# A change to a kernel

A Trainium2 kernel in raw Bass. Each change is traced through the code before it is run; then its result is given, and at the end why.

## The inputs

From the reference program:

~~~python
D_MODEL = 1024
BATCH = 1
SEQ = 512
DEPTH = 2
DEC_BATCH = 8
DEC_SEQ = 8
PAST_LEN = 4096
PAGE_SIZE = 128
N_EVEN = (DEPTH + 1) // 2
N_ODD = DEPTH // 2
MIX_W = D_MODEL
GROUP_W = MIX_W // 2
H_A = 4
DK_A = GROUP_W // H_A
DV_A = GROUP_W // H_A
CONV_W = 4
CHUNK_A = 64
HD_B = 64
H_B = GROUP_W // HD_B
LR_W = 64
LR_A = 64
LR_G = 128
GN_EPS = 64e-5
H_C = 4
DV_C = GROUP_W // H_C
DK_C = DV_C // 2
LR_GK = 16
GLA_NORM = 16.0
CHUNK_C = 16
H_D = 4
DV_D = GROUP_W // H_D
DK_D = DV_D // 2
CHUNK_D = 64
D_FF = ((8 * D_MODEL // 3 + 255) // 256) * 256
N_MOD = 9
EPS = 1e-6
QK_A = H_A * DK_A
V_A = H_A * DV_A
A_WIDTHS = (QK_A, QK_A, V_A, H_A, H_A, V_A)
V_B = H_B * HD_B
B_WIDTHS = (V_B, V_B, V_B, LR_W, LR_A, LR_G)
QK_C = H_C * DK_C
V_C = H_C * DV_C
C_WIDTHS = (QK_C, QK_C, V_C, LR_GK, V_C)
QK_D = H_D * DK_D
V_D = H_D * DV_D
D_WIDTHS = (QK_D, QK_D, V_D, H_D, H_D, V_D)
P_A = sum(A_WIDTHS)
P_B = sum(B_WIDTHS)
P_C = sum(C_WIDTHS)
P_D = sum(D_WIDTHS)
P_EVEN = P_A + P_B
~~~

The reference program's inputs, by name, type and shape:

~~~text
x_prompt: float32 [1, 512, 1024]
x_sample: float32 [8, 8, 1024]
c_prompt: float32 [1, 1024]
c_sample: float32 [8, 1024]
state_xbuf_even: float32 [1, 8, 3, 1024]
state_delta: float32 [1, 8, 4, 128, 128]
state_rwkv: float32 [1, 8, 8, 64, 64]
state_gla: float32 [1, 8, 4, 64, 128]
state_mlstm_c: float32 [1, 8, 4, 64, 128]
state_mlstm_n: float32 [1, 8, 4, 64]
state_mlstm_m: float32 [1, 8, 4]
w_mod: float32 [2, 1024, 9216]
b_mod: float32 [2, 9216]
norm_gain: float32 [2, 3, 1024]
final_gain: float32 [1024]
w_ffn_gate: float32 [2, 2, 1024, 2816]
w_ffn_up: float32 [2, 2, 1024, 2816]
w_ffn_down: float32 [2, 2, 2816, 1024]
w_in_even: float32 [1, 1024, 3848]
w_out_even: float32 [1, 1024, 1024]
conv_w: float32 [1, 4, 1536]
a_log: float32 [1, 4]
dt_bias: float32 [1, 4]
gain_a: float32 [1, 128]
mu_b: float32 [1, 1792]
w0_b: float32 [1, 512]
w_w2: float32 [1, 64, 512]
a0_b: float32 [1, 512]
w_a2: float32 [1, 64, 512]
w_g2: float32 [1, 128, 512]
k_k: float32 [1, 512]
k_a: float32 [1, 512]
r_k: float32 [1, 8, 64]
lnx_gain: float32 [1, 512]
lnx_bias: float32 [1, 512]
w_in_odd: float32 [1, 1024, 3096]
w_out_odd: float32 [1, 1024, 1024]
w_gk2: float32 [1, 16, 256]
b_gk: float32 [1, 256]
gain_c: float32 [1, 128]
b_i: float32 [1, 4]
b_f: float32 [1, 4]
gain_d: float32 [1, 128]
~~~

## The kernel

This version passes the check below. Parts that the changes do not touch are left out, as marked.

~~~python
import concourse.bass as bass
from concourse import mybir
F32 = mybir.dt.float32
F32R = mybir.dt.float32r
ACT = mybir.ActivationFunctionType
ALU = mybir.AluOpType
P = 128
D = 1024
KT = D // P
TP = 512
NSEQ = 8
TS = 8
# ... lines 13 to 22 left out
MT = 3 * KT
# ... lines 24 to 41 left out
WORK = 24736
ARENA = WORK - KT * T
# ... lines 44 to 46 left out
class Phase:
    def __init__(self, nc):
        self.nc, self.sems = nc, {}
    def sem(self, name):
        if name not in self.sems:
            self.sems[name] = self.nc.alloc_semaphore(f"{name}_{self.nc.next_id()}")
        return self.sems[name]
# ... lines 54 to 65 left out
class Modulation:
    def __init__(self, k, s, sublayer, slots, by_vector, group=0, tiles=(0, MT), banks=(6, 7)):
        self.k, self.sublayer, self.slot, self.tiles, self.banks = k, sublayer, slots, tiles, banks
        self.landed = [s.sem(f"mod{group}_landed{b}") for b in range(len(slots))]
        self.done, self.copied, self.turned, self.biased, self.finished = (
            s.sem(f"mod{group}_{n}") for n in ("done", "copied", "turned", "biased", "finished"))
        self.parts = len(banks)
        self.steps = KT * self.parts
        self.per = (tiles[1] - tiles[0]) // (4 * self.parts)
        self.by_vector = by_vector[:, 0:self.parts * self.per * P]
        self.has_scale, self.has_gate = tiles[0] == 0, tiles[1] == MT
        self.all = self.has_scale + self.has_gate
        if sublayer == 0:
            self.source = k.io["w_mod_first"][0:2 * KT] if self.has_scale else k.io["w_mod_first"][2 * KT:3 * KT]
        else:
            self.source = k.io["w_mod"][(sublayer - 1) * self.steps:sublayer * self.steps]
# ... lines 82 to 88 left out
        kt, part, slot = step // self.parts, step % self.parts, step % slots
# ... lines 90 to 139 left out
EDGES, EDGES_EVEN, EDGES_WIDE = (0, 288, 576), (0, 300, 576), (0, 300, 600)
# ... lines 141 to 154 left out
class Unit:
    def __init__(self, stage, m, sides, nth):
        self.stage, self.kind, self.m, self.sides, self.nth = stage, stage.kind, m, sides, nth
        self.pieces, self.seven = [], None
    def cols(self):
        return slice(self.stage.edges[self.sides[0]], self.stage.edges[self.sides[-1] + 1])
class Stage:
    def __init__(self, kind, sublayer, edges, source=None):
        self.kind, self.sublayer, self.edges, self.source = kind, sublayer, edges, source
        self.units, self.of = [], {}
        n = TILES[kind]
        self.row = EVEN_ROW if kind == "proj_even" else \
            [(m + {"up": UP_FIRST, "proj_odd": NARROW}.get(kind, 0)) % n for m in range(n)]
    def earlier(self, u, back):
        at = self.row.index(u.m) - back
        return max(self.of[self.row[at], a].nth for a in u.sides) + 1 if at >= 0 else 0
    def ended(self, back):
        return self.of[self.row[-1 - back], 0].nth + 1
    def sevens(self):
        return [u for u in self.units if u.seven is not None]
    @property
    def first(self):
        return self.units[0].pieces[0][0]
    @property
    def last(self):
        return self.units[-1].pieces[-1][0]
    def side_first(self, a):
        return next(u.pieces[0][0] for u in self.units if a in u.sides)
    def side_last(self, a):
        return [u.pieces[-1][0] for u in self.units if a in u.sides][-1]
# ... lines 185 to 191 left out
class Piece:
    def __init__(self, u, raw, ready, place, free_behind, nth_split):
        self.u, self.raw, self.ready, self.place = u, raw, ready, place
        self.free_behind, self.nth_split = free_behind, nth_split
        self.width = raw.shape[1] if raw is not None else 0
class Load:
    def __init__(self, src, to, landed, piece):
        self.src, self.to, self.landed, self.piece = src, to, landed, piece
        self.freed = []
class SevenProducts:
    def __init__(self, k, s, stage, norm, number):
        self.k, self.stage, self.norm = k, stage, norm
        self.number, self.split = number, 4 * number
        rotated = 2 * (PLAIN % 2)
        self.pairs = [(b + rotated) % 4 for b in range(4)]
        low = lambda t: k.low_r[:, t * T:(t + 2) * T].rearrange("p (k t) -> p k t", k=KT // 2)
        lower, upper = slice(0, KT // 2), slice(KT // 2, KT)
        b11, b21, b12, b22 = (norm.temp[a][:, half] for a in range(2) for half in (lower, upper))
        self.b11, self.b21, self.b12, self.b22 = b11, b21, b12, b22
        self.mixed = {"t3": b22, "t1": b12, "t2": b11, "t4": b21}
        self.high = {"t2": low(10), "t3": low(14), "t1": low(18), "t4": norm.high[1][:, lower]}
        self.low = {"t2": low(12), "t3": low(16), "t1": low(20), "t4": norm.low[1][:, lower]}
        self.order = ("t3", "t1", "t2", "t4")
# ... lines 215 to 219 left out
        done = self.split + self.order.index(name)
# ... lines 221 to 244 left out
class Norm:
    def __init__(self, k, s, number, stage, after, mod):
        self.k, self.stage, self.after, self.mod_of = k, stage, after, mod
        self.even = stage.kind == "proj_even"
        self.summed, self.rooted, self.inverse = (s.sem(f"n{number}_{n}") for n in ("summed", "rooted", "inverse"))
        self.scaled, self.high_done, self.low_done = (
            [s.sem(f"n{number}_{n}{a}") for a in range(2)] for n in ("scaled", "high", "low"))
        self.edges = after.edges if after else EDGES
        self.mod = k.mods[stage.sublayer % 2].rearrange("p (m s) -> p m s", s=NC)
        tiled = lambda v: v.rearrange("p (k t) -> p k t", k=KT)
        temp, high = tiled(k.big_buf[:, 0:KT * T]), tiled(k.h_r)
        low = tiled(k.h_low_ff if stage.kind == "up" else k.low_r[:, 0:KT * T])
        e = stage.edges
        self.temp = [temp[:, :, e[a]:e[a + 1]] for a in range(2)] if not self.even else \
            [temp[:, :, 0:e[1]], tiled(k.big_buf[:, 2 * KT * T:2 * KT * T + KT * (e[2] - e[1])])]
        self.high = [high[:, :, e[a]:e[a + 1]] for a in range(2)]
        self.low = [low[:, :, e[a]:e[a + 1]] for a in range(2)] if not self.even else \
            [low[:, :, 0:e[1]], tiled(k.low_r[:, KT * T:KT * (T + e[2] - e[1])])]
        self.prompt = (0, self.edges[1], TP)
        n = self.in_one = TP - self.edges[1]
        s1 = self.temp[1][:, :, n:].rearrange("p k (s t) -> p k s t", s=NSEQ)
        self.padded, self.samples = s1, s1[:, :, :, PAD:] if self.even else s1
        if self.even:
            self.xbuf_loaded, self.padding, self.last_rows = s.sem("xbuf_loaded"), s.sem("padding"), s.sem("last_rows")
            self.xbuf_stored, self.x_kept = s.sem("xbuf_stored"), s.sem("x_kept")
# ... lines 270 to 294 left out
        for kt in range(KT):
# ... lines 296 to 334 left out
        for kt in range(KT + 1):
# ... lines 336 to 354 left out
class Final:
    def __init__(self, k, s, after):
        self.k, self.after, self.edges = k, after, after.edges
        self.summed, self.rooted, self.inverse, self.scaled, self.stored = (
            s.sem(f"final_{n}") for n in ("summed", "rooted", "inverse", "scaled", "stored"))
# ... lines 360 to 374 left out
        for kt in range(KT):
# ... lines 376 to 379 left out
    def store(self, sp, a):
        lo, hi = self.edges[a], self.edges[a + 1]
        for half in range(2):
            sp.wait_ge(self.scaled, a * KT + (half + 1) * KT // 2)
            tiles = slice(half * KT // 2, (half + 1) * KT // 2)
            sp.dma_start(self.k.io["y_out"][:, tiles, lo:hi],
                         self.k.big_buf[:, 0:KT * T].rearrange("p (k t) -> p k t", t=T)[:, tiles, lo:hi])\
                .then_inc(self.stored, 16)
# ... lines 388 to 395 left out
class Schedule:
    def __init__(self, phase, **steps):
        self.count = {e: {n: i + 1 for i, n in enumerate(names)} for e, names in steps.items()}
        for e, names in steps.items():
            assert len(set(names)) == len(names), (e, [n for n in names if names.count(n) > 1])
        self.sems = {e: phase.sem(f"{e}_steps") for e in steps}
        self.said = {e: 0 for e in steps}
# ... lines 403 to 408 left out
class OddGates:
    def __init__(self, k, s, stage, mod):
        self.k, self.stage, self.mod = k, stage, mod
        at = lambda t, n=1: k.arena[:, LOW + t * T:LOW + (t + n) * T]
        row = lambda ap: ap[0:4, 0:T]
        spare = k.consts[:, 3 * D + T:3 * D + 2 * T]
        self.x, self.soft_x = k.arena[:, 6 * D:6 * D + 2 * T], at(11, 2)
        self.col_rows, self.resets16, self.resets = at(13), at(14), at(15)
        self.lf, self.soft, self.fsum = row(at(16)), row(at(17)), row(at(18))
        self.lfm = self.e_row = self.soft
        self.ig, self.fg, self.m = row(k.big_buf[:, 29 * T:30 * T]), row(spare), row(k.square)
        self.igm = self.floor = self.fg
        small = 6 * D + 2 * T
        self.before, self.m0, self.bound, self.m_last = (
            k.arena[0:4, small + 8 * i:small + 8 * i + w] for i, w in enumerate((NCH, NSEQ, NSEQ, NSEQ)))
        self.w2 = k.gated[0:16, 0:2 * P]
        self.narrow = k.big_buf[:, NARROW * T:(NARROW + 1) * T]
        self.q = Schedule(s, pe=["gk0", "gk1", "cols"],
                          act=["soft_f", "ends_m", "ends_e", "soft_x", "cols"],
                          dve=["gates", "fg", "ig", "clear", "lf0", "lf", "fsum", "lfm", "bound1", "bound2", "igm", "cut_f",
                               "cut_i", "m", "floor", "m_last", "a", "before0", "before", "fm", "w_p", "w_s", "e_p", "e_s",
                               "x0", "x1", "s1", "s2", "b0", "b1", "b16_0", "b16_1"])
        self.loaded, self.stored, self.filled, self.abs_f, self.exp_f, self.abs_x, self.exp_x = (
            s.sem(f"gates_{n}") for n in ("loaded", "stored", "filled", "abs_f", "exp_f", "abs_x", "exp_x"))
# ... lines 433 to 435 left out
    def store(self, sp):
        sp.wait_ge(*self.q.after("dve", "m_last"))
        sp.dma_start(self.k.io["mm_p_out"], self.m[:, TP - 1:TP]).then_inc(self.stored, 16)
        sp.dma_start(self.k.io["mm_s_out"], self.m_last).then_inc(self.stored, 16)
        sp.wait_ge(self.stored, 32)
    def constants(self, pool):
# ... lines 442 to 448 left out
        did, after = self.q.did, self.q.after
# ... lines 450 to 469 left out
        did, after = self.q.did, self.q.after
# ... lines 471 to 477 left out
        did, after = self.q.did, self.q.after
# ... lines 479 to 482 left out
        did, after = self.q.did, self.q.after
# ... lines 484 to 500 left out
        did, after = self.q.did, self.q.after
# ... lines 502 to 510 left out
        did, after = self.q.did, self.q.after
# ... lines 512 to 534 left out
        did, after = self.q.did, self.q.after
# ... lines 536 to 560 left out
        did, after = self.q.did, self.q.after
# ... lines 562 to 574 left out
class EvenGates:
    def __init__(self, k, s, stage, mod):
        self.k, self.stage, self.mod = k, stage, mod
        self.big = lambda t, n=1: k.big_buf[:, t * T:(t + n) * T]
        self.part = lambda i: self.big(Z_A + i)
        self.decay = lambda i: self.big(V_A + i)
        self.w2, self.packs = lora_weights(k), [k.arena[:, LOW + 8 * T + 5440 + 64 * i:LOW + 8 * T + 5504 + 64 * i] for i in range(2)]
        self.resets = k.consts[:, 3 * D + T:3 * D + 2 * T]
        self.roots = [k.square[0:8], k.arena[0:8, 6 * D + T:6 * D + 2 * T]]
        self.softp, self.rows_b = self.big(Z_A + 3)[0:4], self.big(Z_A + 2)[0:4]
        self.order = [even_tile(m) for m in EVEN_STAGED if even_tile(m) < Z_A or even_tile(m) in (LR_B, G_B)]
        self.rate = k.arena[0:4, 6 * D + 2 * T:6 * D + 2 * T + 1]
        self.q = Schedule(s, pe=[f"w{i}" for i in range(4)] + [f"sums{g}" for g in range(3)]
                          + [f"spread{i}" for i in range(8)] + ["cols"],
                          act=["sig_w0", "sig_w1", "sig_w2", "squares0", "sig_w3", "squares1", "root0", "squares2", "root1",
                               "abs", "exp", "ln", "exp_a_log", "beta", "exp_to_end", "cols", "exp_gc"],
                          dve=[x for i in range(4) for x in (f"w{i}", f"lc{i}")] + ["inverse0", "inverse1"]
                          + [f"unit{i}" for i in range(4)] + ["rows_b", "rows_clear", "relu", "unit4"]
                          + ["softplus", "g", "gc", "to_end_p", "to_end_s", "unit5", "unit6", "unit7", "beta_gc"])
        self.loaded, self.filled, self.shaped, self.finished_tiles = (
            s.sem(f"even_{n}") for n in ("loaded", "filled", "shaped", "finished_tiles"))
    def load(self, sp):
        sp.dma_start(self.w2, self.k.io["w_wa2"].rearrange("p (i f) -> p i f", i=4)).then_inc(self.loaded, 16)
    def constants(self, pool):
# ... lines 599 to 621 left out
    def rank(self, pe, i):
        k = self.k
        if i == 0:
            pe.wait_ge(self.loaded, 16)
            pe.wait_ge(self.mod.finished, self.mod.all)
# ... lines 627 to 672 left out
    def finish_tile(self, act, tile, tile_done, count):
# ... lines 674 to 677 left out
        act.wait_ge(tile_done, count)
# ... lines 679 to 683 left out
    def squares(self, act, g):
        if g == 0:
            act.wait_ge(self.mod.finished, self.mod.all)
# ... lines 687 to 698 left out
        did, after = self.q.did, self.q.after
        rows, dt_bias = self.k.rows, self.k.par("dt_bias")
# ... lines 701 to 713 left out
        k, did, after = self.k, self.q.did, self.q.after
# ... lines 715 to 743 left out
        did, after, rows = self.q.did, self.q.after, self.k.rows
# ... lines 745 to 754 left out
        did, after, rows, softp = self.q.did, self.q.after, self.k.rows, self.softp
# ... lines 756 to 782 left out
class EarlyWeights:
    def __init__(self, k, name):
        self.k, self.name, self.count = k, name, 2
        self.landed = [k.nc.alloc_semaphore(f"{name}_landed{b}") for b in range(self.count)]
# ... lines 787 to 798 stand in the diff
        + [[k.ring_r[:, (1 + part) * D:(2 + part) * D] for part in range(2)]]
    silu = [k.arena[:, 6 * D + b * T:6 * D + (b + 1) * T] for b in range(2)]
# ... lines 801 to 812 left out
    with nc.cleanup_on_exit():
        s = Phase(nc)
        landed = (early.landed if early else []) + [s.sem(f"w_landed{b}") for b in range(early.count if early else 0, RAW)]
        high_done, low_done, piece_done = (s.sem(n) for n in ("w_high_done", "w_low_done", "piece_done"))
        silu_done, act_done, act_high_done, act_low_done = (
            s.sem(n) for n in ("silu_done", "act_done", "act_high_done", "act_low_done"))
        sample_done, taken, squared, added = (s.sem(n) for n in ("sample_done", "taken", "squared", "added"))
        staged, tile_done, chain, evacuated = (s.sem(n) for n in ("staged", "tile_done", "chain", "evacuated"))
        source_high, source_low = s.sem("source_high"), s.sem("source_low")
        loaded, sig_ready, cs_ready, base_ready = (s.sem(n) for n in ("loaded", "sig_ready", "cs_ready", "base_ready"))
        x_loaded, params_loaded = s.sem("x_loaded"), s.sem("params_loaded")
        first_squared, first_added, cleared = s.sem("first_squared"), s.sem("first_added"), s.sem("cleared")
        gated_out = s.sem("gated_out")
        tokens_shifted, tokens_mixed, tokens_high, tokens_low, weights_mixed = (
            s.sem(n) for n in ("tokens_shifted", "tokens_mixed", "tokens_high", "tokens_low", "weights_mixed"))
        product_done, part_copied, part_added, late_high, late_low = (
            s.sem(n) for n in ("product_done", "part_copied", "part_added", "late_high", "late_low"))
# ... lines 830 to 856 left out
        for number, stage in enumerate(stages):
            kind = "res" if stage.kind in TAIL_SKEW else stage.kind
            for m, sides in order_of(stage, begin or number > 0):
# ... lines 860 to 869 left out
                elif stage.kind == "up" and stage.row.index(m) >= PLAIN:
                    u.seven = n = len(sevens)
                    sevens.append(u)
                    gate, up = (load_of(src) for src, _, _ in sources)
# ... lines 874 to 924 left out
        odd = [stage for stage in stages if stage.kind == "proj_odd"]
# ... lines 926 to 933 left out
        def emptied(engine, stage, m, sides):
            u = max((stage.of[m, a] for a in sides), key=lambda v: v.nth)
            if u in by_act:
                engine.wait_ge(gated_out, by_act.index(u) + 1)
            else:
                engine.wait_ge(evacuated, by_dve.index(u) + 1)
# ... lines 940 to 943 left out
        def silu_freed(engine, u):
            before = u.nth if u.nth and up_units[u.nth - 1].seven is not None else u.nth - 1
            if before > 0:
                engine.wait_ge(act_done, before)
# ... lines 948 to 990 left out
        with nc.Block() as block:
# ... lines 992 to 1053 left out
            def _(pool):
# ... lines 1055 to 1063 left out
                for number, stage in enumerate(stages):
                    if stage.kind == "up":
                        if number:
                            pool.wait_ge(piece_done, stage.first)
                        for u in stage.sevens():
                            n = u.seven
                            gate, up = u.gate.to, u.up.to
# ... lines 1071 to 1103 left out
            def _(pe):
# ... lines 1105 to 1155 left out
                for u in units:
# ... lines 1157 to 1182 left out
                    for piece in u.pieces:
# ... lines 1184 to 1188 left out
                        for kt in range(lo, hi):
# ... lines 1190 to 1192 left out
                            if u.kind == "down" and u.m == 0:
                                up = up_before[stage]
# ... lines 1195 to 1254 left out
            def background(program):
# ... lines 1256 to 1259 left out
                for done_stage, norm in after_norm.items():
                    consumer = norm.stage if isinstance(norm, Norm) else None
                    for a in range(2):
                        begins = done_stage.side_last(a) + 2
                        ends_at = consumer.side_first(a) if consumer else begins
                        count = 11 if a == 0 else 14
# ... lines 1266 to 1445 left out
            def _(dve):
# ... lines 1447 to 1492 left out
                def hidden_low(up, kt):
                    at = hidden(kt)
                    dve.wait_ge(late_high, late_count(up, kt))
                    split_low(dve, k.big_buf[:, at], k.low_r[:, at], k.big_r[:, at]).then_inc(late_low, 1)
                def add(u):
# ... lines 1498 to 1502 left out
                    if begin and u is stages[1].units[0]:
                        dve.wait_ge(first_gate.finished, 1)
# ... lines 1505 to 1571 left out
                if begin:
# ... lines 1573 to 1580 left out
                    for a in range(2):
                        norms[stages[0]].reciprocal(dve, a)
                    dve.wait_ge(params_loaded, 16)
                    first_mod.finish(dve)
                    scales = [norms[stages[0]].dve(dve, a) for a in range(2)]
# ... lines 1586 to 1590 left out
                    advance(scales[1], 1)
                if stages[0].source:
                    if early:
# ... lines 1594 to 1599 stand in the diff
                            low(0)
                    low(1)
                behind = background(lambda norm, a: norm.dve(dve, a) if norm.after else scales[a])
                for i in range(total + 1):
# ... lines 1604 to 1606 left out
                    if u and u.kind == "up":
# ... lines 1608 to 1634 left out
                    for stage in stages:
                        if stage.kind == "proj_even" and i == stage.first:
                            for b in range(STAGES):
                                last = dve.memset(staging[b][:, 0:PAD], 0.0)
                            last.then_inc(cleared, 1)
# ... lines 1640 to 1677 left out
def finish_even(k, constants):
# ... lines 1679 to 1689 left out
    with nc.cleanup_on_exit():
        s = Phase(nc)
        ranked, spread_out, rated, sloped, shifted, united, multiplied = (
            s.sem(n) for n in ("ranked", "spread_out", "rated", "sloped", "shifted", "united", "multiplied"))
        with nc.Block() as block:
            @block.sync
            def _(sp):
                sp.wait_ge(constants.landed, 32)
# ... lines 1698 to 1741 left out
def carve(region, at=0):
    def take(n):
        nonlocal at
        at += n
        assert at <= region.shape[-1], (at, region.shape)
        return region[:, at - n:at]
# ... lines 1748 to 1750 left out
def even_prompt_orders():
# ... lines 1752 to 1760 left out
    for c in range(NCH):
# ... lines 1762 to 1768 left out
        act += at(c, each("C1", "CT1") + each("B2", "BT2") + each("C3") + ["RVt"] + each("Y16") + ["RBt"] + each("Y32")
                  + two("RW")) + ahead(["E", "exp_ref", "exp_E", "DT", "eR", "D"]) + at(c, ["RKt"])
        act += at(c, each("Y64") + each("PZ64")) + ahead(["off_1", "off_2"]) + at(c, ["U"]) + ahead(["off_0"]) \
            + at(c, ["O", "RY"])
        dve += at(c, ["Rq", "Kq", "KQD"] + each("P1") + two("rbm") + each("P2") + two("kam") + each("P3") + two("krm")
                  + each("T16") + ["VB", "KD"] + each("PZ16") + ["S0s", "W1", "W2"] + each("T32"))
# ... lines 1775 to 1780 left out
def even_prompt_release(job):
# ... lines 1782 to 1785 left out
              "o": "O", "ry": "RY"}
    by_dve = {"kk": "M0", "mt": "mtm", "kq": "KQD", "rb": "rbm", "ka": "kam", "kr": "krm", "vt": "VB",
# ... lines 1788 to 1794 stand in the diff
    H, Q = 4 * n, 4 * BLOCK
# ... lines 1796 to 1802 stand in the diff
    full = [new() for _ in G]
# ... lines 1804 to 1810 stand in the diff
    blocks = (top, bottom)
    def half_of(g):
        return bottom if g == 1 else top
    def diagonal(g):
        return v4(A[0])[:, :, 0:BLOCK] if g == 0 else v4(A[g])
    with nc.cleanup_on_exit():
# ... lines 1817 to 1823 stand in the diff
            return k.big_buf[:, t * T:(t + count) * T].rearrange("p (h t) -> p h t", t=T)[:, :, c * CH:c * CH + n]
        def htokens(t, c):
# ... lines 1826 to 1828 left out
            return lambda w: v[:, :, None].to_broadcast([P, 4, w])
        with nc.Block() as block:
# ... lines 1831 to 1840 stand in the diff
                pool.memset(RS, 0.0).then_inc(zeroed, 1)
                pool.wait_ge(zeroed, 2)
                for g in G:
                    pool.memset(v4(full[g], bottom)[:, :, 0:BLOCK], 0.0).then_inc(zeroed, 1)
                pool.wait_ge(zeroed, 2 + len(G))
                for c in chunks:
# ... lines 1847 to 1857 left out
                    pool.tensor_tensor(v4(qg), tokens(Q_A, c), v4(eR2[c % 2]), ALU.mult)\
# ... lines 1859 to 1862 left out
            def _(pe):
                def claim(job, c):
                    i = number[f"{job}@{c}"]
                    if i >= 8:
                        earlier, _, of = pe_steps[i - 8].partition("@")
                        engine, step = even_prompt_release(earlier)
                        pe.wait_ge(*after(engine, step, of))
# ... lines 1870 to 1946 left out
                for c in chunks:
# ... lines 1948 to 1984 left out
                    if c == 0:
                        pe.wait_ge(zeroed, 2 + len(G))
# ... lines 1987 to 2008 left out
                    pe.wait_ge(*after("dve", "S0s", c))
# ... lines 2010 to 2165 left out
            def _(dve):
# ... lines 2167 to 2199 left out
                def weighted(c):
                    dve.wait_ge(*after("act", "exp_E", c))
                    tt(htokens(NEG_KK, c), htokens(NEG_KK, c), E(c)[:, :, 0:n], ALU.mult).then_inc(*did("Aq", c))
                    tt(htokens(KK_A, c), htokens(KK_A, c), v4(En), ALU.mult).then_inc(*did("Bq", c))
                def delta_lower(c):
# ... lines 2205 to 2209 left out
                    tt(v4(Dm), v4(Dm), col(c, ROW_BETA)(n), ALU.mult).then_inc(*did("M1", c))
# ... lines 2211 to 2228 left out
                for c in chunks:
# ... lines 2230 to 2233 left out
                    tt(v4(Kq), tokens(K_B, c), v4(En), ALU.mult).then_inc(*did("Kq", c))
                    dve.wait_ge(*after("pe", "kq", c))
                    dve.wait_ge(*after("act", "DT", c))
                    tt(KQD, bank("kq", c), DT, ALU.mult).then_inc(*did("KQD", c))
# ... lines 2238 to 2257 left out
                    if c == 0:
                        dve.wait_ge(zeroed, 2 + len(G))
                    else:
                        dve.wait_ge(*after("dve", "RSn", c - 1))
                    tt(v4(S0s), v4(RS), eref2[c % 2].rearrange("p (t i) -> p t i", t=4).to_broadcast([P, 4, 64]), ALU.mult)\
                        .then_inc(*did("S0s", c))
# ... lines 2264 to 2289 left out
                    tt(v4(S), v4(S), last, ALU.mult).then_inc(*did("S1", c))
                    dve.wait_ge(*after("dve", "S1", c))
                    tt(S, S, bank("s", c), ALU.add).then_inc(*did("S3", c))
                    dve.wait_ge(*after("pe", "rs", c))
                    tt(S0s, S0s, bank("rs", c)[:, 0:256], ALU.add).then_inc(*did("RS1", c))
                    dve.wait_ge(*after("dve", "RS1", c))
                    tt(v4(RS), v4(S0s), E(c)[:, :, n:n + 1].to_broadcast([P, 4, 64]), ALU.mult).then_inc(*did("RSn", c))
class TokenRoots:
    def __init__(self, k, s, take):
        self.units, self.sample_units = 8 * NCH, 8
        self.spread = take(4 * NCH * P)[0:self.units]
        self.pack = {x: take(64) for x in "ay"}
        self.roots = {x: take(P)[0:self.units] for x in "ay"}
        self.inverses = {x: take(P)[0:self.units] for x in "ay"}
        self.sample_roots = {x: take(64)[0:self.sample_units] for x in "ay"}
        self.sample_inverses = {x: take(64)[0:self.sample_units] for x in "ay"}
        self.filled, self.ready = s.sem("roots_filled"), s.sem("roots_ready")
    def constants(self, pool):
# ... lines 2308 to 2354 left out
def even_tail_orders():
# ... lines 2356 to 2361 left out
    act = ["E", "exp_E", "DT", "D", "eR", "sqa", "RVB", "RKt", "sqy0", "sqy1", "C", "roota", "sqy2", "sqy3", "B2",
           "KO", "RKO", "RW", "U", "RU", "rooty", "bb0", "bb1", "bb2", "bb3", "sqa_s", "sqy_s", "roota_s", "rooty_s"]
    dve = ["Et", "Eref", "d", "dU", "dL", "Aq", "Rq", "Bq", "Kq", "rk0", "M0", "M1", "KQD", "ctr0", "ctr1", "mtka", "mm",
           "rbkr", "mtA", "P0", "VB", "KD", "k_copy", "QG", "ctr2", "ctr3", "rk1", "rk2", "rk3", "CT", "bv0", "P1", "bv1",
           "bv2", "inva", "P2", "bv3", "na0", "na1", "W1", "W2", "na2", "na3"] + each("outa") \
        + ["Uw", "invy", "bv_s", "O_0", "O_1", "RY", "ny0", "aff0", "outy0", "ny1", "aff1", "outy1", "ctr_s",
           "ny2", "aff2", "outy2", "inva_s", "S0a", "S0b", "S1a", "S1b", "ny3", "aff3", "outy3", "na_s", "outa_s",
           "invy_s", "S2a", "S2b", "S3a", "S3b", "ny_s", "gain_s", "aff_s", "outy_s", "RS0", "RS1", "RS2", "RS3"]
    pool = ["RVw", "Sg0", "Sg1", "Sg2", "Sg3", "bias_s", "RUw", "RSd0", "RSd1", "RSd2", "RSd3"]
    return pe, act, dve, pool
def even_tail_release(job):
# ... lines 2373 to 2380 left out
        return "dve", by_dve[job]
    name, t = job[:-1], job[-1]
# ... lines 2383 to 2389 stand in the diff
    take = carve(k.work[:, 0:WORK - 4 * T])
    AR, BK, KQg, B0, C, CT, B2, VB, W, KO, RKO = (take(w) for w in (512, 512, 512, 384, 384, 384, 384, 256, 256, 512, 512))
    Pt, BK_masked, RBKR = take(384), take(640), take(512)
    BT, KA = BK_masked[:, 0:384], BK_masked[:, 384:640]
    RB, KR = RBKR[:, 0:256], RBKR[:, 256:512]
    DT, Dm, KQD, eR = take(128), take(128), take(128), take(256)
# ... lines 2396 to 2402 stand in the diff
    half = lambda g: slice(64 * g, 64 * g + 64)
    big_p = lambda t: k.big_buf[:, t * T:t * T + TP]
    h_p = lambda t: k.h[:, t * T:t * T + TP]
    big_s = lambda t, count=4: k.big_buf[:, t * T:(t + count) * T].rearrange("p (h t) -> p h t", t=T)[:, :, TP:T]
# ... lines 2407 to 2410 left out
    RVs, RUs = lambda t: RVw[:, t * 512:(t + 1) * 512], sq_y
# ... lines 2412 to 2416 left out
    over = lambda mask, count: mask[:, None, :].to_broadcast([P, count, 64])
    heads = [(t, g, 2 * t + g) for t in range(2) for g in range(2)]
    pairs = [(t, g) for t in range(4) for g in range(2)]
    with nc.cleanup_on_exit():
        ph = Phase(nc)
        roots = TokenRoots(k, ph, take)
# ... lines 2423 to 2429 stand in the diff
            def _(sp):
                sp.dma_start(S, k.io["delta_in"]).then_inc(states_in, 16)
                sp.dma_start(RS, k.io["rwkv_in"]).then_inc(states_in, 16)
                sp.dma_start(w2, k.io["w_g2"]).then_inc(loaded, 16)
                sp.wait_ge(*after("dve", "RY"))
                sp.wait_ge(*after("pool", "Sg3"))
# ... lines 2436 to 2446 stand in the diff
                did = lambda nm: sched.did("pool", nm)
                own = k.half("own8")[:, 0:NSEQ, None]
                def by_sequence(step, out, source):
                    for t in range(4):
                        last = tt(out(t).rearrange("p (q v) -> p q v", q=NSEQ),
                                  source[:, None, t * 64:(t + 1) * 64].to_broadcast([P, NSEQ, 64]),
                                  own.to_broadcast([P, NSEQ, 64]), ALU.mult)
                    last.then_inc(*did(step))
                roots.constants(pool)
                pool.wait_ge(*after("act", "RVB"))
                by_sequence("RVw", RVs, Vt)
                pool.wait_ge(*after("act", "eR"))
                pool.wait_ge(*after("pe", "ko"))
                for h in range(4):
                    Sh = S[:, h * 1024:(h + 1) * 1024].rearrange("p (s v) -> p s v", s=NSEQ)
# ... lines 2462 to 2468 left out
                for t in range(4):
                    Rt = RS[:, t * 512:(t + 1) * 512].rearrange("p (s v) -> p s v", s=NSEQ)
                    pool.wait_ge(*after("dve", f"RS{t}"))
                    tt(Rt, Rt, E4[:, t, :, TS:TS + 1].to_broadcast([P, NSEQ, 64]), ALU.mult).then_inc(*did(f"RSd{t}"))
            @block.tensor
            def _(pe):
# ... lines 2475 to 2580 left out
                pe.wait_ge(states_in, 32)
# ... lines 2582 to 2654 left out
                pe.wait_ge(loaded, 16)
# ... lines 2656 to 2666 left out
                pe.wait_ge(*after("dve", "Uw"))
# ... lines 2668 to 2695 left out
            def _(act):
# ... lines 2697 to 2705 left out
                act.activation(En.rearrange("p (b i) -> p b i", i=TS), e9[:, :, 1:], ACT.Exp, scale=-1.0).then_inc(*did("E"))
# ... lines 2707 to 2709 left out
                act.activation(DT, DT, ACT.Exp).then_inc(*did("DT"))
                act.wait_ge(*after("dve", "dL"))
                act.activation(Dm, Dm, ACT.Exp, scale=-1.0).then_inc(*did("D"))
# ... lines 2713 to 2720 left out
                act.wait_ge(*after("pe", "suma"))
                roots.root(act, "a", bank("suma"), k.eps[:, 0:1], 1.0 / P).then_inc(*did("roota"))
# ... lines 2723 to 2728 stand in the diff
                copy("U", "u", U)
                copy("RU", "ru", RU)
# ... lines 2731 to 2745 left out
            def _(dve):
# ... lines 2747 to 2775 left out
                def delta_state(h):
                    for part, x in enumerate("ab"):
# ... lines 2778 to 2780 left out
                        tt(of, of, bank(f"s{h}{x}"), ALU.add).then_inc(*did(f"S{h}{x}"))
# ... lines 2782 to 2786 left out
                tt(v2(Dm), v2(bank("R")[:, 0:128]), col(ROW_GC, m), ALU.subtract).then_inc(*did("d"))
                w_("d")
                tt(v2(DT), v2(Dm), over(k.half("cut_below8"), 2), ALU.add).then_inc(*did("dU"))
                w_("dU")
                tt(v2(Dm), v2(Dm), over(k.half("not_below8"), 2), ALU.add).then_inc(*did("dL"))
# ... lines 2792 to 2794 left out
                tt(bk4[:, :, 0], h_s(KK_A), v4(En), ALU.mult).then_inc(*did("Bq"))
                tt(bk4[:, :, 1], big_s(K_B), v4(En), ALU.mult).then_inc(*did("Kq"))
# ... lines 2797 to 2804 left out
                tt(KQD, bank("kkq")[:, 128:256], DT, ALU.mult).then_inc(*did("KQD"))
# ... lines 2806 to 2859 left out
                last.then_inc(*did("Uw"))
# ... lines 2861 to 2901 left out
                for t in range(4):
                    of = RS[:, t * 512:(t + 1) * 512]
                    dve.wait_ge(*after("pe", f"rs{t}"))
                    tt(of, of, bank(f"rs{t}"), ALU.add).then_inc(*did(f"RS{t}"))
# ... lines 2906 to 2927 left out
    of = lambda i, names: names(ODD_ORDER[i]) if i < len(ODD_ORDER) else []
# ... lines 2929 to 2943 left out
def odd_release(job):
    name = job.partition("@")[0]
    by_act = {"lg": "Lexp", "rw": "xw", "vct": "Vc", "vdt": "Vd", "klt": "KL"}
    by_dve = {"qk_0": "DM_0", "qk_1": "DM_1", "qk": "DM", "kdt": "KE", "at_0": "AT_0", "at_1": "AT_1", "at": "AT",
              "sc": "SC_1", "sd": "SD_1", "tc": "GC", "td": "GD", "t_0": "GD_0", "t_1": "GD_1"}
# ... lines 2949 to 2955 stand in the diff
    pe_steps, act_steps, dve_steps, pool_steps = odd_orders()
    take = carve(k.arena[:, 0:ARENA - 3 * T])
    keep = carve(k.h)
    twice = lambda cols: [take(cols), take(cols)]
    X, Xn, xl, Qd, Kd, Kl = take(4 * n), take(2 * n), take(2 * n), take(2 * n), take(2 * n), take(2 * n)
    F, KQ = take(6 * n), take(6 * n)
    Lexp, xw, squares, U = take(4 * n), take(2 * n), take(8 * n + 4), take(8 * n)
# ... lines 2963 to 2965 left out
    ends, stats = twice(4), take(40)
    wide = 2 * NSEQ * m + m
    QbS, qwS, KLm, KEm = take(wide), take(wide), take(NSEQ * P), take(NSEQ * P)
    ends_s, n_last, n_in, n_out = take(4 * NSEQ), take(2), take(2 * NSEQ), take(2 * NSEQ)
    SC, SD = keep(2 * P), keep(2 * (P + 1))
    SCs, SDs = keep(2 * NSEQ * P), keep(2 * NSEQ * (P + 1))
# ... lines 2972 to 2974 left out
    with_n = lambda ap, heads: ap.rearrange("p (h v) -> p h v", h=heads)
# ... lines 2976 to 2979 left out
    half = lambda g: slice(64 * g, 64 * g + 64)
    sd_parts = ((0, 3), (3, 6), (6, 8))
# ... lines 2982 to 2988 stand in the diff
        fixed = {"co_0": 0, "co_1": 1, "do_0": 2, "do_1": 3, "co": 0, "do": 2}
        size = lambda c: m if c == SAMPLE else n
# ... lines 2991 to 2993 left out
        def tokens(t, c, count=4):
            return k.big_buf[:, t * T:(t + count) * T].rearrange("p (h t) -> p h t", t=T)[:, :, c * CH:c * CH + size(c)]
        with nc.Block() as block:
            @block.sync
            def _(sp):
                rows = lambda name: k.io[name].rearrange("p (b v) -> p b v", v=P)
                sp.dma_start(SCs, k.io["gla_in"]).then_inc(states_in, 16)
# ... lines 3001 to 3019 stand in the diff
                did = lambda nm, c: sched.did("pool", f"{nm}@{c}")
                def relative(c, i):
# ... lines 3022 to 3073 left out
                last.then_inc(cleared, 1)
                for i in places:
# ... lines 3076 to 3081 left out
                    if c == SAMPLE:
                        pool.wait_ge(states_in, 48)
                        pool.tensor_copy(with_n(SDs, 2 * NSEQ)[:, :, P], n_in).then_inc(cleared, 1)
# ... lines 3085 to 3087 left out
                pool.tensor_copy(n_last, with_n(SD, 2)[:, :, P]).then_inc(n_ready, 1)
                pool.wait_ge(*after("dve", "SD5", SAMPLE))
                pool.tensor_copy(n_out, with_n(SDs, 2 * NSEQ)[:, :, P]).then_inc(n_ready, 1)
            @block.tensor
            def _(pe):
                def claim(job, c):
                    if job not in fixed:
                        i = number[f"{job}@{c}"]
                        if i >= 4:
                            engine, step = odd_release(ring[i - 4])
                            pe.wait_ge(*after(engine, step, ring[i - 4].partition("@")[2]))
# ... lines 3099 to 3105 left out
                def front(c):
# ... lines 3107 to 3118 left out
                    pe.wait_ge(constants.landed, 32)
# ... lines 3120 to 3191 left out
                def outputs(c, i):
# ... lines 3193 to 3198 left out
                    else:
                        pe.wait_ge(cleared, 1)
                    if c == SAMPLE:
                        pe.wait_ge(cleared, 2)
# ... lines 3203 to 3350 left out
            def _(dve):
# ... lines 3352 to 3419 left out
                def sums(c, i):
                    heads = 2 if c == SAMPLE else 4
                    if c != SAMPLE:
                        for kind, job, state, width, at in (("C", "sc", SC, P, 0), ("D", "sd", SD, P + 1, 2)):
                            dve.wait_ge(*after("pe", job, c))
                            dve.wait_ge(*after("pool", f"e{kind}", c))
                            for t in range(2):
                                of = slice(t * width, (t + 1) * width)
                                stt(out=state[:, of], in0=state[:, of], scalar=ends[i % 2][:, at + t:at + t + 1],
                                    in1=bank(job, c)[:, of], op0=ALU.mult, op1=ALU.add).then_inc(*did(f"S{kind}_{t}", c))
# ... lines 3430 to 3443 left out
                    if i == 0:
                        dve.wait_ge(cleared, 1)
# ... lines 3446 to 3457 left out
                def sample_states(c):
# ... lines 3459 to 3461 left out
                    for kind, x, state, width, first, count, at in jobs:
# ... lines 3463 to 3468 left out
                        last.then_inc(*did(f"S{kind}{x}", c))
# ... lines 3470 to 3501 left out
class Kernel:
    def __init__(self, nc, io):
# ... lines 3504 to 3508 left out
        self.io = io
# ... lines 3510 to 3525 left out
        self.work = sb("work", WORK)
# ... lines 3527 to 3543 left out
        self.rows = sb("rows", T)
# ... lines 3545 to 3570 left out
def build(nc, io):
    k = Kernel(nc, io)
    tile = lambda kt: V_C + kt if kt < 4 else V_D + kt - 4
    constants = MixerConstants(k, "even")
# ... lines 3575 to 3591 stand in the diff
def by_feature(v):
    n, f = v.shape
    return v.reshape(n, f // P, P).transpose(2, 0, 1).reshape(P, n * (f // P))
def pack(i):
# ... lines 3596 to 3616 left out
    odd = cat([wo[:, 0:c_lr], wo[:, c_z:d0], wo[:, d0:d0 + 1024], wo[:, d0 + 1032:],
# ... lines 3618 to 3679 left out
OUTPUTS = {
# ... lines 3681 to 3705 left out
def kernel(**inputs):
# ... lines 3707 to 3710 left out
    io = {n: nc.dram_tensor(n + "_dram", a.shape, F32, kind="ExternalInput").ap() for n, a in arrays.items()}
    io |= {n: nc.dram_tensor(n + "_dram", s, F32, kind="ExternalOutput").ap() for n, s in OUTPUTS.items()}
# ... lines 3713 to 3715 left out
~~~

## The check

Each version is built for the chip and then run in the instruction-level simulator with its race detector on. The run must end, and the outputs must be finite and agree with the reference within bounds. A version can fail by a data race, a semaphore race, a deadlock, NaN or inf, wrong values, a read of memory that it has not written, or a refusal by the build. The simulator fills memory that was never written with NaN and refuses most reads of bytes that still belong to an earlier tile.

## Change 1, to the kernel above

~~~diff
--- before.py
+++ after.py
@@ -787,12 +787,19 @@
     def load(self, sp):
         for b in range(self.count):
             sp.dma_start(self.k.arena[:, b * D:(b + 1) * D], self.k.io[self.name][b]).then_inc(self.landed[b], 16)
+class StatesStored:
+    def __init__(self, k, name, count):
+        self.done, self.all = k.nc.alloc_semaphore(f"{name}_states_stored"), 16 * count
+    def store(self, sp, out, source):
+        sp.dma_start(out, source).then_inc(self.done, 16)
+    def finished(self, engine):
+        engine.wait_ge(self.done, self.all)
 class MixerConstants:
     def __init__(self, k, name):
         self.k, self.landed = k, k.nc.alloc_semaphore(f"{name}_constants_landed")
     def load(self, sp, lo, hi):
         sp.dma_start(self.k.consts[:, lo:hi], self.k.io["consts_in"][:, lo:hi]).then_inc(self.landed, 16)
-def dense_chain(k, stages, begin=False, final=False, early=None, constants=None):
+def dense_chain(k, stages, begin=False, final=False, early=None, constants=None, stored=None):
     nc = k.nc
     raw = [k.arena[:, 0:D], k.arena[:, D:2 * D], k.ring[:, 0:D]]
     split = [[k.weights_r[:, (2 + 2 * i + part) * D:(3 + 2 * i + part) * D] for part in range(2)] for i in range(2)] \
@@ -1594,6 +1601,8 @@
                         low(0)
                     for kt in range(KT):
                         dve.wait_ge(source_high, kt + 1)
+                        if kt == KT // 2:
+                            stored.finished(dve)
                         split_low(dve, stages[0].source(kt), k.low_r[:, kt * T:(kt + 1) * T],
                                   k.low_r[:, (KT + kt) * T:(KT + kt + 1) * T]).then_inc(source_low, 1)
                         if kt == KT // 2 and not early:
@@ -1788,7 +1797,7 @@
               "kt": "KD", "x1": "P1", "x2": "P2", "x3": "P3", "tr16": "T16", "z16": "PZ16", "tr32": "T32", "z32": "PZ32",
               "tr64": "T64", "ks": "W1", "ru": "RU", "s": "S3", "rs": "RS1"}
     return ("act", by_act[name] + g) if name in by_act else ("dve", by_dve[name] + g)
-def even_prompt(k):
+def even_prompt(k, stored):
     nc = k.nc
     n, G, chunks = CH, EVEN_STREAMS, range(NCH)
     pe_steps, act_steps, dve_steps, pool_steps = even_prompt_orders()
@@ -1796,7 +1805,9 @@
     take = carve(k.work[:, 0:WORK - 4 * T])
     new = lambda cols=H: take(cols)
     eR2, Em2, eref2 = [new(), new()], [new(4 * (n + 1)), new(4 * (n + 1))], [new(4), new(4)]
-    En, Dm, DT, qg = new(), new(), new(), new()
+    En, Dm, DT = new(), new(), new()
+    S, RS = new(512), new(256)
+    qg = new()
     A = [Dm, new(Q), new(Q)]
     off = [new(Q) for _ in G]
     B, BT, C, CT, Pt, Ms16, Ms32 = ([new(Q) for _ in G] for _ in range(7))
@@ -1804,7 +1815,7 @@
     Rq, Kq, KQD, KD, VBt, Vt, Bt, Kt = (new() for _ in range(8))
     KA, KR, RB = ([None, new(), new()] for _ in range(3))
     W, RW = new(), new()
-    S, RS, S0s = new(512), new(256), new(256)
+    S0s = new(256)
     v4 = lambda ap, part=slice(0, P): ap[part].rearrange("p (h n) -> p h n", h=4)
     bc = lambda m: m[:, None, :].to_broadcast([P, 4, m.shape[-1]])
     top, bottom = slice(0, BLOCK), slice(BLOCK, P)
@@ -1817,7 +1828,7 @@
         ph = Phase(nc)
         sched = Schedule(ph, pe=pe_steps, act=act_steps, dve=dve_steps, pool=pool_steps)
         number = {j: i for i, j in enumerate(pe_steps)}
-        states_out, zeroed = ph.sem("states_out"), ph.sem("zeroed")
+        zeroed = ph.sem("zeroed")
         bank = lambda job, c: k.psum[number[f"{job}@{c}"] % 8]
         after = lambda e, nm, c: sched.after(e, f"{nm}@{c}")
         def tokens(t, c, count=4):
@@ -1831,10 +1842,9 @@
             @block.sync
             def _(sp):
                 sp.wait_ge(*after("dve", "S3", NCH - 1))
-                sp.dma_start(k.io["delta_p_out"], S).then_inc(states_out, 16)
+                stored.store(sp, k.io["delta_p_out"], S)
                 sp.wait_ge(*after("dve", "RSn", NCH - 1))
-                sp.dma_start(k.io["rwkv_p_out"], RS).then_inc(states_out, 16)
-                sp.wait_ge(states_out, 32)
+                stored.store(sp, k.io["rwkv_p_out"], RS)
             @block.gpsimd
             def _(pool):
                 pool.memset(S, 0.0).then_inc(zeroed, 1)
@@ -2383,7 +2393,7 @@
     if name in ("mean", "bonus", "spa", "spy", "gate"):
         return "dve", {"mean": "ctr", "bonus": "bv", "spa": "na", "spy": "ny", "gate": "outy"}[name] + t
     return "dve", job.upper() if job.startswith("rs") else "S" + job[1:]
-def even_tail(k, early):
+def even_tail(k, early, prompt_stored, stored):
     nc = k.nc
     m = NSEQ * TS
     pe_steps, act_steps, dve_steps, pool_steps = even_tail_orders()
@@ -2396,7 +2406,7 @@
     Em, En = take(4 * NSEQ * (TS + 1)), take(256)
     KD, U, VtBt, Kt, RW, RU = take(256), take(256), take(512), take(256), take(256), take(256)
     Vt, Bt = VtBt[:, 0:256], VtBt[:, 256:512]
-    S, RS, Uw, RVw = take(32 * P), take(4 * NSEQ * 64), take(2048), take(2048)
+    S, Uw, RVw, RS = take(32 * P), take(2048), take(2048), take(4 * NSEQ * 64)
     w2 = k.big_buf[:, LR_B * T:LR_B * T + 512]
     v2 = lambda ap: ap.rearrange("p (t i) -> p t i", t=2)
     v4 = lambda ap: ap.rearrange("p (t i) -> p t i", t=4)
@@ -2423,7 +2433,7 @@
         sched = Schedule(ph, pe=pe_steps, act=act_steps, dve=dve_steps, pool=pool_steps)
         number = {j: i for i, j in enumerate(pe_steps)}
         after = sched.after
-        states_in, states_out, loaded, restored = (ph.sem(x) for x in ("states_in", "states_out", "loaded", "restored"))
+        states_in, loaded, restored = (ph.sem(x) for x in ("states_in", "loaded", "restored"))
         bank = lambda job: k.psum[number[job] % 8]
         with nc.Block() as block:
             @block.sync
@@ -2436,11 +2446,10 @@
                 early.load(sp)
                 sp.dma_start(k.x, k.x_kept).then_inc(restored, 16)
                 sp.wait_ge(*after("dve", "S3b"))
-                sp.dma_start(k.io["delta_s_out"], S).then_inc(states_out, 16)
+                stored.store(sp, k.io["delta_s_out"], S)
                 sp.wait_ge(*after("pool", "RSd3"))
-                sp.dma_start(k.io["rwkv_s_out"], RS).then_inc(states_out, 16)
+                stored.store(sp, k.io["rwkv_s_out"], RS)
                 sp.wait_ge(restored, 16)
-                sp.wait_ge(states_out, 32)
             @block.gpsimd
             def _(pool):
                 tt = pool.tensor_tensor
@@ -2723,6 +2732,7 @@
                 square_y(2)
                 square_y(3)
                 copy("B2", "sq2", B2)
+                prompt_stored.finished(act)
                 copy("KO", "ko", KO)
                 copy("RKO", "rko", RKO)
                 copy("RW", "rw", RW)
@@ -2949,7 +2959,7 @@
     if name in by_act:
         return "act", by_act[name]
     return "dve", by_dve[name] if name in by_dve else name.upper()
-def odd_mixer(k, early, constants):
+def odd_mixer(k, early, constants, stored):
     nc = k.nc
     n, m = CH, NSEQ * TS
     places = range(len(ODD_ORDER))
@@ -2982,7 +2992,7 @@
     with nc.cleanup_on_exit():
         ph = Phase(nc)
         sched = Schedule(ph, pe=pe_steps, act=act_steps, dve=dve_steps, pool=pool_steps)
-        states_in, states_out, cleared, n_ready = (ph.sem(x) for x in ("states_in", "states_out", "cleared", "n_ready"))
+        states_in, cleared, n_ready = (ph.sem(x) for x in ("states_in", "cleared", "n_ready"))
         after = lambda e, nm, c: sched.after(e, f"{nm}@{c}")
         ring = [j for j in pe_steps if not odd_output(j)]
         number = {j: i for i, j in enumerate(ring)}
@@ -3001,19 +3011,18 @@
                 sp.dma_start(with_n(SDs, 2 * NSEQ)[:, :, 0:P], rows("mc_in")).then_inc(states_in, 16)
                 sp.dma_start(n_in, k.io["mn_in"]).then_inc(states_in, 16)
                 sp.wait_ge(*after("dve", "SD_1", NCH - 1))
-                sp.dma_start(k.io["gla_p_out"], SC).then_inc(states_out, 16)
-                sp.dma_start(rows("mc_p_out"), with_n(SD, 2)[:, :, 0:P]).then_inc(states_out, 16)
+                stored.store(sp, k.io["gla_p_out"], SC)
+                stored.store(sp, rows("mc_p_out"), with_n(SD, 2)[:, :, 0:P])
                 sp.wait_ge(n_ready, 1)
-                sp.dma_start(k.io["mn_p_out"], n_last).then_inc(states_out, 16)
+                stored.store(sp, k.io["mn_p_out"], n_last)
                 sp.wait_ge(*after("act", "KL", ODD_ORDER[-1]))
                 early.load(sp)
                 sp.wait_ge(*after("dve", "SC3", SAMPLE))
-                sp.dma_start(k.io["gla_s_out"], SCs).then_inc(states_out, 16)
+                stored.store(sp, k.io["gla_s_out"], SCs)
                 sp.wait_ge(*after("dve", "SD5", SAMPLE))
-                sp.dma_start(rows("mc_s_out"), with_n(SDs, 2 * NSEQ)[:, :, 0:P]).then_inc(states_out, 16)
+                stored.store(sp, rows("mc_s_out"), with_n(SDs, 2 * NSEQ)[:, :, 0:P])
                 sp.wait_ge(n_ready, 2)
-                sp.dma_start(k.io["mn_s_out"], n_out).then_inc(states_out, 16)
-                sp.wait_ge(states_out, 96)
+                stored.store(sp, k.io["mn_s_out"], n_out)
             @block.gpsimd
             def _(pool):
                 tt = pool.tensor_tensor
@@ -3575,17 +3584,18 @@
     dense_chain(k, [Stage("up", 0, EDGES), Stage("down", 0, EDGES_EVEN), Stage("proj_even", 1, EDGES_WIDE)],
                 begin=True, constants=constants)
     finish_even(k, constants)
-    even_prompt(k)
+    prompt_stored, stored = StatesStored(k, "even_prompt", 2), StatesStored(k, "even_sample", 2)
+    even_prompt(k, prompt_stored)
     early = EarlyWeights(k, "w_out_even")
-    even_tail(k, early)
+    even_tail(k, early, prompt_stored, stored)
     constants = MixerConstants(k, "odd")
     dense_chain(k, [Stage("out", 1, EDGES, source=lambda kt: k.big_buf[:, kt * T:(kt + 1) * T]),
                     Stage("up", 2, EDGES), Stage("down", 2, EDGES), Stage("up", 3, EDGES), Stage("down", 3, EDGES),
-                    Stage("proj_odd", 4, EDGES)], constants=constants, early=early)
-    early = EarlyWeights(k, "w_out_odd")
-    odd_mixer(k, early, constants)
+                    Stage("proj_odd", 4, EDGES)], constants=constants, early=early, stored=stored)
+    early, stored = EarlyWeights(k, "w_out_odd"), StatesStored(k, "odd", 6)
+    odd_mixer(k, early, constants, stored)
     dense_chain(k, [Stage("out", 4, EDGES, source=lambda kt: k.big_buf[:, tile(kt) * T:(tile(kt) + 1) * T]),
-                    Stage("up", 5, EDGES), Stage("down", 5, EDGES)], final=True, early=early)
+                    Stage("up", 5, EDGES), Stage("down", 5, EDGES)], final=True, early=early, stored=stored)
 def tile_weights(w):
     c, m = w.shape
     return w.reshape(c // P, P, m // P, P).transpose(2, 1, 0, 3).reshape(m // P, P, c)
~~~

### Trace

**1. The diff, hunk by hunk.**
- New class `StatesStored`: one semaphore, target `16 * count`, methods `store` and `finished`.
- `dense_chain` gains `stored=None`. Its source split gains `stored.finished(dve)` at `kt == KT // 2`.
- `even_prompt`: `S` (512) and `RS` (256) move up in `k.work`, before `qg`; `states_out` and its wait of 32 go.
- `even_tail`: `RS` moves behind `Uw` and `RVw`. The wait of 32 goes, and act gains `prompt_stored.finished(act)` before `copy("KO", ...)`.
- `odd_mixer`: six stores go to `stored`, and the wait of 96 goes.
- `build`: creates the objects with counts 2, 2 and 6, and passes them on.

**2. Counts and names.** `even_prompt` stores twice, giving 32 against `16 * 2`. `even_tail` stores twice, also 32. `odd_mixer` stores SC, SD, n_last, SCs, SDs and n_out, giving 96 against `16 * 6`. Each wait asks for the whole total of its own semaphore. The Trainium skill's DMA page says only the full count shows that all data has landed, and a full total cannot be met by part of the transfers. No early crossing is possible.

**3. Is `stored` ever None at the new wait?** The wait sits under `if stages[0].source:`. The first `dense_chain` starts with `Stage("up", 0, EDGES)`, whose source is None, so it skips it. The two chains with a source both pass `stored=stored`. With KT = 8 the wait is met once, at kt = 4. It cannot deadlock, since the stores were issued in the block before.

**4. Semaphore lifetime.** The new semaphores are allocated in `build`, outside each `with nc.cleanup_on_exit()`, as `EarlyWeights.landed` is. An increment that lands after the phase's exit therefore hits a semaphore that the phase did not allocate. The phase-local `states_out` names are gone together with all their uses. No clear against a late increment shows here.

**5. Prompt states against the tail.** Four heads on 128-row chunks with blocks of 64 give H = 512. The offsets of `even_prompt` are:
- `eR2`: 1024.
- `Em2`: 2 * 516 = 1032, to 2056.
- `eref2`: 8, to 2064.
- `En, Dm, DT`: 1536, to 3600.
- `S`: 3600 to 4112.
- `RS`: 4112 to 4368.

In the tail `AR, BK, KQg` end at 1536, `B0, C, CT, B2` at 3072, `VB` at 3328 and `W` at 3584. `KO` is 3584 to 4096 and `RKO` 4096 to 4608. So the in-flight sources lie under exactly `KO` and `RKO`. Both copies follow `prompt_stored.finished(act)` on act. The `act` list has "B2" before "KO" and then "RKO", which matches the place of the wait. The printed lines show no earlier writer of either tile. This half is closed by that act wait.

**6. Where do the tail's states lie?** Going on from 4608: `Pt` to 4992, `BK_masked` to 5632, `RBKR` to 6144, `DT, Dm, KQD, eR` to 6784. `Em` (4*8*9 = 288) and `En` (256) reach 7328. KD, U, VtBt, Kt, RW and RU add 1792, reaching 9120. Then:
- `S`: 9120 to 13216.
- `Uw`: to 15264.
- `RVw`: to 17312.
- `RS`: 17312 to 19360.

The sum of that line is unchanged (4096 + 2048 * 3), so later tiles do not move and no space is added.

**7. What does the next chain write there?** The chain's scratch is the arena, with `ARENA = WORK - KT * T` = 24736 - 4608 = 20128. `work` and `arena` must share bytes: 24736 + 20128 columns of fp32 would be about 175 KiB per partition before `big_buf`. The alias lines and the value of `LOW` are left out. Limits can be read, though. Gate scratch ends near `6 * D + 2 * T + 32` = 7328. `low_r` needs 22 tiles, since `low(20)` covers `t` to `t + 2`, and 7328 + 12672 = 20000 nearly fills the arena. Hence LOW lies about between 7328 and 7456, if the arena begins where `work` begins.

**8. The source split by hand, with LOW near 7456.** The call is `split_low(dve, source(kt), low_r[kt * T ...], low_r[(KT + kt) * T ...])`, so the high halves are written at LOW + 576 kt and the low halves at LOW + 4608 + 576 kt.
- kt = 0: high 7456 to 8032, low 12064 to 12640. The low half is inside `S`.
- kt = 1: high to 8608, low 12640 to 13216, inside `S`.
- kt = 2: high 8608 to 9184, over the start of `S` at 9120.
- kt = 4: high 9760 to 10336, inside `S`; low 14368 to 14944, clear of both states.
- kt = 7: high 11488 to 12064, inside `S`; low to 16672, below `RS` at 17312.

**9. Is the store of `S` finished before these writes?** The wait on the target of 32 comes on dve at kt = 4. Dve has by then written the low halves of kt 0 to 3, after only `dve.wait_ge(source_high, kt + 1)`. The high writer signals `source_high` and gets no new wait in the diff; its lines are left out. In the tail SP issues `stored.store(sp, k.io["delta_s_out"], S)`, waits for `RSd3`, issues the RS store and waits for `restored`. The `restored` DMA was issued before the S store, and the skill's DMA page gives no completion order between DMAs of one queue, so that wait says nothing about S. The removed `sp.wait_ge(states_out, 32)` was what kept the bytes. A DMA reading `S` can thus overlap a write of the split, with nothing ordering them.

**10. Does moving RS help?** At its old place, 13216 to 15264, `RS` would lie under low tiles 2 to 5; at 17312 it lies above the split. That removes the RS overlap, not the S one. A different arena base could shift the arithmetic. With the arena starting at 4608, `S` would cover arena 4512 to 8608, hence weight and silu buffers and high tiles 0 and 1, still written before kt = 4.

**11. The odd mixer.** `SC, SD, SCs, SDs` are carved from `k.h`, which the norm writes only behind the dve wait. `n_last` and `n_out` lie late in the arena carve, at offsets that depend on left-out lines. Whether they fall under low tiles 4 to 7 cannot be fixed from the print. The last chain waits for 96 at kt = 4, so all six stores are tracked.

**12. Weighing.** Counts, names and the prompt half hold. The riskiest access is the split's write into `low_r` for kt 0 to 3, over the tail's `S`, while its 2 MiB store may be reading. A long RS chain runs between the store and the split, so the values may come out right, but no semaphore orders the two. The forecast is a data race. It is tempered by the unseen alias lines and the unseen high writer.

Verdict before the run: it fails with a data race (chance of passing: 40 in 100).

### Result

The version failed with a data race.

~~~text
RaceCondition: Single-core race (core 0)
WRITE(low_r_51) without proper synchronization with prior op READ(work) that updates even_sample_states_stored to 16, but this WRITE only waited on even_sample_states_stored >= 0 since its last clear or decrement (612 increments before that are not counted). The prior op is SDMA packets on HWDGE queue of SP (qSPDynamicHW) engines 0,1,2,3,4,5,6,7,8,9,10,11,12,13,14,15 (#187 on engine 0).
Prior Instruction I-12072 :  SP DMACopy wait:S[dve_steps_12055]>=78 out=[dt.float32@delta_s_out_dram_set:[[4096, 128], [1, 4096]]] in=[dt.float32@work_set+9120:[[24736, 128], [1, 4096]]] queue=qSPDynamicHW mode=Copy oob_is_err=True cce_op=AluOpType.bypass single_packet=False ant_dge_precooked=True  update:S[even_sample_states_stored]+=16
Current Instruction I-22461 : ACT Activation out=[dt.float32r@low_r_51_set:[[12672, 128], [1, 576]]] in=[dt.float32@big_buf_set:[[17280, 128], [1, 576]], 0, 1, 0] func=ActivationFunctionType.Copy  update:S[source_high_12931]++1
~~~

## Trying a fix

Steps 9 and 10 found it, except for RS. The reader I-12072 is the store of S, work columns 9120 to 13216; the writer I-22461 is ACT's first high tile, low_r tile 0, with source_high and no count of the store. Tile 0 meeting S fits a likely arena base of 4608.

~~~diff
--- before.py
+++ after.py
@@ -1602,5 +1602,5 @@
                     for kt in range(KT):
                         dve.wait_ge(source_high, kt + 1)
-                        if kt == KT // 2:
+                        if kt == 0:
                             stored.finished(dve)
                         split_low(dve, stages[0].source(kt), k.low_r[:, kt * T:(kt + 1) * T],
@@ -2449,4 +2449,5 @@
                 stored.store(sp, k.io["delta_s_out"], S)
                 sp.wait_ge(*after("pool", "RSd3"))
+                sp.wait_ge(stored.done, 16)
                 stored.store(sp, k.io["rwkv_s_out"], RS)
                 sp.wait_ge(restored, 16)
~~~

SP waits for 16 while only the store of S has been issued, so S is free before the block ends and ACT writes. RS stays deferred: with the likely base its first overlap is low tile 1, so DVE now takes the full count at kt = 0. The totals 32 and 96 stay. The remaining risk is the odd mixer's n_last and n_out: their offsets rest on left-out lines, and they could lie under a high tile that ACT writes unguarded. Chance of passing: 77 in 100.

The patched version passed the check.

The pass confirms that the two waits suffice together; neither was tested alone, and the patched version was not run on a chip. The patch cures the fault. It gives up the overlap of the `S` store with the next chain, and holds the `RS` store's issue until that store is done. At `kt == 0` DVE waits one tile earlier than the likely base needs for `RS`. The same line moves the wait in the chain after the odd mixer, where the print does not show which tile needs it. That base is a guess at left-out lines. With it, step 8 placed its tiles 4608 columns too low, so the fault was found by step 9 and by step 10's alternative base, not by step 8.

## Why change 1 failed

The rule is that each engine that overwrites a DMA's source must be ordered behind the end of that DMA's reads, here by its full completion count. It comes from the message and from the Trainium skill's DMA page, by which only the full count shows that a DMA is done. Before the change, SP's wait for 32 at the end of `even_tail` gave that order to every engine of the next chain. Afterwards the only new wait there was on DVE, and ACT writes its high tiles without it.

With step 7's limit of 7456 for `LOW` and the likely base of 4608, high tiles 0 and 1 are `work` columns 12064 to 13216, the last 1152 of `S`. Low tile 1, 17248 to 17824, is the first to meet `RS` at 17312, so kt 1 to 3 were unguarded there too (likely; no run reported it).

A chip has no other ordering here, so late packets could store overwritten states.

The trace in hindsight. Step 9 decided it: the removed wait of 32 was what protected `S`, and the high writer gets none.

False, given the message and the likely base of 4608:
- Step 8, "high 7456 to 8032, low 12064 to 12640": 12064 to 12640 and 16672 to 17248. The other bullets are off by 4608 as well. Low tile 0 is not inside `S`, low tile 1 meets `RS`, high tile 2 starts at 13216 behind `S`, and high tiles 4 and 7 (14368 to 14944, 16096 to 16672) meet neither state. Low tile 4 (18976 to 19552) meets `RS`, and low tile 7 (20704 to 21280) lies above it.
- Step 10, "under low tiles 2 to 5": high tiles 2 to 5. "it lies above the split" and "That removes the RS overlap": low tiles 1 to 4 cover 17248 to 19552, so `RS` was exposed as well.
- Step 12, "for kt 0 to 3, over the tail's `S`": of the split's writes, high tiles 0 and 1.

Step 10's alternative base was right about those two tiles. Steps 7, 8 and 11 rested on left-out lines; the result settles that ACT's first high write does not wait for the store. The patched version's pass raised no race over `n_last` and `n_out`, which step 11 left open, with DVE's wait at kt = 0; it does not fix their offsets.

To carry over. When a store's completion wait moves from the end of one phase into the next, map the source bytes onto every buffer the next phase writes, and check that each writing engine, not just one, is ordered behind the full count before its first overlapping write.
